# Start-up of the kernel: a new operand for the TensorE warm-up matmuls and an early activation-table load on ScalarE

A Trainium2 kernel in Tile, reviewed for correctness before it was run.

## The reference

~~~python
import math
import jax, jax.numpy as jnp
from jax import lax
import numpy as np
D_MODEL = 1024
BATCH = 1
SEQ = 256
DEPTH = 2
N_MIXERS = 2
HEAD_DIM = 64
A_Q_HEADS = D_MODEL // HEAD_DIM
A_KV_HEADS = A_Q_HEADS // 4
A_GROUP = A_Q_HEADS // A_KV_HEADS
WINDOW = 128
B_HEADS = D_MODEL // HEAD_DIM
BLOCK = 128
REL_BUCKETS = 32
REL_MAX_DIST = 128
D_FF = 2816
EPS = 1e-6
FORGET_BIAS_INIT = 2.0
N_A_LAYERS = (DEPTH + 1) // 2
N_B_LAYERS = DEPTH // 2
A_IN = (A_Q_HEADS + 2 * A_KV_HEADS) * HEAD_DIM
B_IN = 3 * B_HEADS * HEAD_DIM + B_HEADS
kernel_name = 'hybrid_swa_sink_fox_macaron_adaln'
def rmsnorm(x, g):
    xf = x.astype(jnp.float32)
    y = xf * lax.rsqrt(jnp.mean(xf * xf, axis=-1, keepdims=True) + EPS) * g.astype(jnp.float32)
    return y.astype(x.dtype)
def modulate(x, g, shift, scale):
    return rmsnorm(x, g) * (1 + scale[:, None, :]) + shift[:, None, :]
def swiglu(h, w13, w2):
    gate, up = jnp.split(h @ w13, 2, axis=-1)
    return (jax.nn.silu(gate) * up) @ w2
def rel_bucket(dist):
    n = jnp.maximum(dist, 0)
    max_exact = REL_BUCKETS // 2
    nf = jnp.maximum(n, 1).astype(jnp.float32)
    large = max_exact + (jnp.log(nf / max_exact) / math.log(REL_MAX_DIST / max_exact)
                         * (REL_BUCKETS - max_exact)).astype(jnp.int32)
    large = jnp.minimum(large, REL_BUCKETS - 1)
    return jnp.where(n < max_exact, n, large)
def swa_mixer(h, w_in, w_out, q_g, k_g, sink, rel_bias):
    B, S, _ = h.shape
    nblk = S // BLOCK
    proj = h @ w_in
    q, k, v = jnp.split(proj, [A_Q_HEADS * HEAD_DIM, (A_Q_HEADS + A_KV_HEADS) * HEAD_DIM], axis=-1)
    q = rmsnorm(q.reshape(B, S, A_KV_HEADS, A_GROUP, HEAD_DIM), q_g) * (HEAD_DIM ** -0.5)
    k = rmsnorm(k.reshape(B, S, A_KV_HEADS, HEAD_DIM), k_g)
    v = v.reshape(B, S, A_KV_HEADS, HEAD_DIM)
    pad = ((0, 0), (BLOCK, 0), (0, 0), (0, 0))
    kp = jnp.pad(k, pad)
    vp = jnp.pad(v, pad)
    qi = jnp.arange(BLOCK)[:, None] + BLOCK
    kj = jnp.arange(2 * BLOCK)[None, :]
    dist = qi - kj
    band = (dist >= 0) & (dist < WINDOW)
    bias = jnp.transpose(rel_bias[rel_bucket(dist)], (2, 0, 1)).astype(jnp.float32)
    bias = bias.reshape(A_KV_HEADS, A_GROUP, BLOCK, 2 * BLOCK)
    sink_f = sink.astype(jnp.float32).reshape(A_KV_HEADS, A_GROUP)[None, :, :, None]
    def block(i):
        start = i * BLOCK
        qb = lax.dynamic_slice_in_dim(q, start, BLOCK, axis=1)
        kb = lax.dynamic_slice_in_dim(kp, start, 2 * BLOCK, axis=1)
        vb = lax.dynamic_slice_in_dim(vp, start, 2 * BLOCK, axis=1)
        s = jnp.einsum('bqhgd,bkhd->bhgqk', qb, kb).astype(jnp.float32) + bias
        valid = band & (start - BLOCK + kj >= 0)
        s = jnp.where(valid, s, -jnp.inf)
        m = jnp.maximum(jnp.max(s, axis=-1), sink_f)
        p = jnp.exp(s - m[..., None])
        denom = jnp.sum(p, axis=-1) + jnp.exp(sink_f - m)
        p = p / denom[..., None]
        return jnp.einsum('bhgqk,bkhd->bqhgd', p.astype(vb.dtype), vb)
    out = lax.map(block, jnp.arange(nblk))
    out = jnp.moveaxis(out, 0, 1).reshape(B, S, A_Q_HEADS * HEAD_DIM)
    return out @ w_out
def fox_mixer(h, w_in, w_out, b_f, q_g, k_g):
    B, S, _ = h.shape
    nblk = S // BLOCK
    HD = B_HEADS * HEAD_DIM
    proj = h @ w_in
    q, k, v, fl = jnp.split(proj, [HD, 2 * HD, 3 * HD], axis=-1)
    q = rmsnorm(q.reshape(B, S, B_HEADS, HEAD_DIM), q_g) * (HEAD_DIM ** -0.5)
    k = rmsnorm(k.reshape(B, S, B_HEADS, HEAD_DIM), k_g)
    v = v.reshape(B, S, B_HEADS, HEAD_DIM)
    log_f = jax.nn.log_sigmoid(fl.astype(jnp.float32) + b_f.astype(jnp.float32))
    F = jnp.transpose(jnp.cumsum(log_f, axis=1), (0, 2, 1))
    kpos = jnp.arange(S)
    def block(i):
        start = i * BLOCK
        qb = lax.dynamic_slice_in_dim(q, start, BLOCK, axis=1)
        Fq = lax.dynamic_slice_in_dim(F, start, BLOCK, axis=2)
        s = jnp.einsum('bqhd,bkhd->bhqk', qb, k).astype(jnp.float32)
        s = s + Fq[..., None] - F[:, :, None, :]
        qpos = start + jnp.arange(BLOCK)
        s = jnp.where(kpos[None, :] <= qpos[:, None], s, -jnp.inf)
        p = jax.nn.softmax(s, axis=-1)
        return jnp.einsum('bhqk,bkhd->bqhd', p.astype(v.dtype), v)
    out = lax.map(block, jnp.arange(nblk))
    out = jnp.moveaxis(out, 0, 1).reshape(B, S, HD)
    return out @ w_out
def setup_inputs(seed: int = 0) -> dict:
    key = jax.random.key(seed)
    ks = jax.random.split(key, 20)
    D = D_MODEL
    def nrm(k, shape, s):
        return jax.random.normal(k, shape, jnp.float32) * s
    return {
        'x': nrm(ks[0], (BATCH, SEQ, D), 1.0),
        'c': nrm(ks[1], (BATCH, D), 1.0),
        'ada_w': nrm(ks[2], (DEPTH, D, 9 * D), 0.5 * D ** -0.5),
        'ada_b': nrm(ks[3], (DEPTH, 9 * D), 0.02),
        'norm_g': 1.0 + nrm(ks[4], (DEPTH, 3, D), 0.02),
        'ffn_w13': nrm(ks[5], (DEPTH, 2, D, 2 * D_FF), D ** -0.5),
        'ffn_w2': nrm(ks[6], (DEPTH, 2, D_FF, D), D_FF ** -0.5),
        'rel_bias': nrm(ks[7], (REL_BUCKETS, A_Q_HEADS), 0.5),
        'swa_w_in': nrm(ks[8], (N_A_LAYERS, D, A_IN), D ** -0.5),
        'swa_w_out': nrm(ks[9], (N_A_LAYERS, A_Q_HEADS * HEAD_DIM, D), (A_Q_HEADS * HEAD_DIM) ** -0.5),
        'swa_q_g': 1.0 + nrm(ks[10], (N_A_LAYERS, HEAD_DIM), 0.02),
        'swa_k_g': 1.0 + nrm(ks[11], (N_A_LAYERS, HEAD_DIM), 0.02),
        'swa_sink': nrm(ks[12], (N_A_LAYERS, A_Q_HEADS), 0.5),
        'fox_w_in': nrm(ks[13], (N_B_LAYERS, D, B_IN), D ** -0.5),
        'fox_w_out': nrm(ks[14], (N_B_LAYERS, B_HEADS * HEAD_DIM, D), (B_HEADS * HEAD_DIM) ** -0.5),
        'fox_b_f': FORGET_BIAS_INIT + nrm(ks[15], (N_B_LAYERS, B_HEADS), 0.1),
        'fox_q_g': 1.0 + nrm(ks[16], (N_B_LAYERS, HEAD_DIM), 0.02),
        'fox_k_g': 1.0 + nrm(ks[17], (N_B_LAYERS, HEAD_DIM), 0.02),
    }
def reference(x, c, ada_w, ada_b, norm_g, ffn_w13, ffn_w2, rel_bias,
              swa_w_in, swa_w_out, swa_q_g, swa_k_g, swa_sink,
              fox_w_in, fox_w_out, fox_b_f, fox_q_g, fox_k_g):
    B = x.shape[0]
    c_act = jax.nn.silu(c)
    for layer in range(DEPTH):
        mod = (c_act @ ada_w[layer] + ada_b[layer]).reshape(B, 3, 3, D_MODEL)
        h = modulate(x, norm_g[layer, 0], mod[:, 0, 0], mod[:, 0, 1])
        x = x + 0.5 * mod[:, 0, 2][:, None, :] * swiglu(h, ffn_w13[layer, 0], ffn_w2[layer, 0])
        h = modulate(x, norm_g[layer, 1], mod[:, 1, 0], mod[:, 1, 1])
        j = layer // N_MIXERS
        if layer % N_MIXERS == 0:
            y = swa_mixer(h, swa_w_in[j], swa_w_out[j], swa_q_g[j], swa_k_g[j], swa_sink[j], rel_bias)
        else:
            y = fox_mixer(h, fox_w_in[j], fox_w_out[j], fox_b_f[j], fox_q_g[j], fox_k_g[j])
        x = x + mod[:, 1, 2][:, None, :] * y
        h = modulate(x, norm_g[layer, 2], mod[:, 2, 0], mod[:, 2, 1])
        x = x + 0.5 * mod[:, 2, 2][:, None, :] * swiglu(h, ffn_w13[layer, 1], ffn_w2[layer, 1])
    return x
_drawn_inputs = setup_inputs
def setup_inputs(seed=0):
    import zlib
    import numpy as np
    out = dict(_drawn_inputs(seed))
    spreads = {}
    factors = {'norm_g': 7.525,
     'swa_q_g': 8.0,
     'swa_k_g': 8.0,
     'swa_sink': 32.004,
     'fox_b_f': 39.192,
     'fox_q_g': 8.0,
     'fox_k_g': 8.0}
    for name, (base, spread) in spreads.items():
        noise = np.random.default_rng([zlib.crc32(name.encode()), seed]).standard_normal(out[name].shape)
        drawn = base * np.exp(spread * noise) if base else spread * noise
        out[name] = __import__('jax').numpy.asarray(drawn.astype(out[name].dtype))
    for name, factor in factors.items():
        out[name] = (out[name] * factor).astype(out[name].dtype)
    return out
~~~

## The kernel before

This version passed the check below.

Parts that the change does not touch are left out, as marked.

~~~python
import bisect
import heapq
import math
import numpy as np
import concourse.bass as bass
import concourse.tile as tile
from concourse import bass_isa, mybir
F32 = mybir.dt.float32
F32R = mybir.dt.float32r
AF = mybir.ActivationFunctionType
ALU = mybir.AluOpType
PSUM = bass.MemoryType.PSUM
DRAM = bass.MemoryType.DRAM
P = 128
W = 1024
D = 1024
KT = D // P
S = 256
DFF = 2816
CH = 256
NST = 4
NCH = DFF // CH
HD = 64
NH = 16
BIG = 1.0e30
EPS = 1e-6
TAIL = 4
PACE = [(0.2, 0.6), (0.6, 1.5), (2.0, 2.75), (2.75, 3.4), (3.4, 3.98), (5.0, 5.95)]
WINDOW = 40e3
HOLD = 600.0
DMARG = 1368.476
BOTH = 1
AHEAD = (3, 3)
LAG = (3, 2)
NZ = 4
HOOK = (0, 0)
ALT = 800.0
EVAC = 8e3
SWITCH = 90.0
TABLE = 1283.0
NWARM = 48
TC = {}
def _pattern(side):
    r, group = [], None
    for w in side.replace("(", " ( ").replace(")", " ) ").split():
        if w == "(":
            group = []
        elif w == ")":
            r.append(group)
            group = None
        elif group is not None:
            group.append(w)
        else:
            r.append([w])
    return r
def _rearranged(cols, pattern, sizes):
    left, right = (_pattern(x)[1:] for x in pattern.split("->"))
    dims, names = [], []
    for g, n in zip(left, cols.shape):
        known = math.prod(sizes[a] for a in g if a in sizes)
        for a in g:
            dims.append(sizes.get(a, n // known))
            names.append(a)
    cols = cols.reshape(dims)
    order = [a for g in right for a in g]
    cols = cols.transpose([names.index(a) for a in order])
    size = dict(zip(names, dims))
    return cols.reshape([math.prod(size[a] for a in g) for g in right])
class Base:
    def __init__(self, pool, shape, dtype, tag, bufs, name):
        self.pool, self.shape, self.dtype, self.tag, self.bufs, self.name = pool, shape, dtype, tag, bufs, name
        self.tile, self.left, self.done, self.key, self.held = None, 0, 0.0, None, False
        self.writer, self.readers = {}, {}
        free = math.prod(shape[1:])
        self.grain = 1 if free <= 64 else 32
    def real(self):
        if self.tile is None:
            kw = {} if self.bufs is None else {"bufs": self.bufs}
            self.tile = self.pool.tile(self.shape, self.dtype, tag=self.tag, name=self.name, **kw)
        return self.tile
class View:
    def __init__(self, base, p, cols, steps):
        self.base, self.p, self.cols, self.steps = base, p, cols, steps
    @property
    def shape(self):
        return (self.p[1] - self.p[0], *self.cols.shape)
    def real(self):
        r = self.base.real()
        for f in self.steps:
            r = f(r)
        return r
    def _with(self, f, p=None, cols=None):
        return View(self.base, p or self.p, self.cols if cols is None else cols, self.steps + [f])
    def __getitem__(self, key):
        k = key if isinstance(key, tuple) else (key,)
        p = self.p
        if k[0] != slice(None):
            p = (self.p[0] + (k[0].start or 0), self.p[0] + k[0].stop)
        return self._with(lambda r: r[key], p, self.cols[k[1:]])
    def rearrange(self, pattern, **sizes):
        return self._with(lambda r: r.rearrange(pattern, **sizes), None, _rearranged(self.cols, pattern, sizes))
    def bitcast(self, dt):
        return self._with(lambda r: r.bitcast(dt))
    def unsqueeze(self, d):
        return self._with(lambda r: r.unsqueeze(d), None, np.expand_dims(self.cols, d - 1))
    def to_broadcast(self, shape):
        return self._with(lambda r: r.to_broadcast(shape), None, np.broadcast_to(self.cols, shape[1:]))
    def custom(self, f):
        return self._with(f)
    def cells(self):
        g = self.base.grain
        cc = {int(c) // g for c in np.unique(self.cols)}
        halves = [h for h in range(2) if self.p[0] < 64 * h + 64 and self.p[1] > 64 * h]
        return [(h, c) for h in halves for c in cc]
class Pool:
    def __init__(self, rec, real, bufs, psum=False):
        self.rec, self.real, self.bufs, self.psum = rec, real, bufs, psum
    def tile(self, shape, dtype, tag=None, name=None, bufs=None):
        b = Base(self.real, shape, dtype, tag or name, bufs, name)
        b.key = (id(self), b.tag)
        b.psum = self.psum
        self.rec.slots[b.key] = bufs or self.bufs
        self.rec.bases.append(b)
        cols = np.arange(math.prod(shape[1:])).reshape(shape[1:])
        return View(b, (0, shape[0]), cols, [])
class Op:
    __slots__ = ("eng", "emit", "dur", "deps", "succ", "bases", "due", "n", "wait", "ready", "start", "end",
                 "bytes", "at", "bg", "urgent", "alts", "paced", "port", "part", "group", "table", "filler")
class Engine:
    def __init__(self, rec, name, real):
        self.rec, self.name, self.real = rec, name, real
    def __getattr__(self, method):
        return lambda *a, **k: self.rec.add(self.name, self.real, method, a, k)
class Recorder:
    def __init__(self):
        self.ops, self.bases, self.slots, self.pe, self.releases = [], [], {}, 0.0, []
        self.bg, self.urgent, self.paced, self.marks, self.group = False, None, None, [], None
        self.filler = False
    def add(self, eng, real, method, a, k):
        out = k.get("out", a[0] if a else None)
        outs = [v for v in (out, k.get("accum_out")) if isinstance(v, View)]
        ins = [v for v in (*a[0 if "out" in k else 1:], *(v for n, v in k.items() if n not in ("out", "accum_out")))
               if isinstance(v, View)]
        o = Op()
        o.emit = self.call(real, method, a, k)
        o.start = None
        o.eng, o.deps, o.succ, o.n, o.bg, o.urgent, o.bytes = eng, {}, [], len(self.ops), self.bg, self.urgent, 0
        o.dur = self.cost(eng, method, out, ins, k, o)
        o.alts, o.port = {eng: (o.dur, o.emit)}, self.shares_port(eng, method, out, a, k)
        o.at, o.paced, o.group, o.part = self.pe, self.paced, self.group, None
        o.table, o.filler = None, self.filler
        if eng == "ACT" and method == "activation":
            o.table = a[2] if a[2] in (AF.Silu, AF.Exp, AF.Ln) else None
        if method == "matmul":
            for kind, v in (("rows", ins[0]), ("cols", outs[0])):
                if v.p[1] - v.p[0] == 64:
                    o.part = kind, v.p[0]
        if eng == "PE":
            self.pe += o.dur
        o.bases = list({id(v.base): v.base for v in outs + ins}.values())
        dep = lambda q: q is not None and q is not o and o.deps.__setitem__(q.n, q)
        for v in ins:
            b = v.base
            for c in v.cells():
                dep(b.writer.get(c))
                b.readers.setdefault(c, {})[eng] = o
            if b.psum and eng != "PE":
                dep(b.writer.get("pe"))
                b.readers.setdefault("pe", {})[eng] = o
        for v in outs:
            b = v.base
            for c in v.cells():
                dep(b.writer.get(c))
                for q in b.readers.pop(c, {}).values():
                    dep(q)
                b.writer[c] = o
            if b.psum and eng == "PE":
                dep(b.writer.get("pe"))
                for q in b.readers.pop("pe", {}).values():
                    dep(q)
                b.writer["pe"] = o
        for q in o.deps.values():
            q.succ.append(o)
        for b in o.bases:
            b.left += 1
        self.ops.append(o)
        return o
    @staticmethod
    def call(real, method, a, k):
        un = lambda v: v.real() if isinstance(v, View) else v
        return lambda: getattr(real, method)(*[un(v) for v in a], **{n: un(v) for n, v in k.items()})
    def also(self, o, engine, method, *a, **k):
        ins = [v for v in (*a[0 if "out" in k else 1:], *(v for n, v in k.items() if n not in ("out", "accum_out")))
               if isinstance(v, View)]
        dur = self.cost(engine.name, method, k.get("out", a[0] if a else None), ins, k, o)
        o.alts[engine.name] = dur, self.call(engine.real, method, a, k)
    @staticmethod
    def shares_port(eng, method, out, a, k):
        if eng == "POOL":
            return method not in ("memset", "dma_start")
        if eng != "DVE":
            return False
        n = sum(isinstance(v, View) and not v.base.psum for v in (k.get("in0"), k.get("in1")))
        return n == 2 or method in ("tensor_scalar", "tensor_copy") and not any(
            isinstance(v, View) and v.base.psum for v in (out, *a, k.get("in0")))
    @staticmethod
    def cost(eng, method, out, ins, k, o):
        n = out.cols.size if isinstance(out, View) else 1
        psum = any(v.base.psum for v in ins)
        if method == "dma_start":
            d = out if isinstance(out, View) else ins[0]
# ... lines 212 to 237 left out
    def run(self, window=None):
        LAT = {("PE", "PE"): 0, ("ACT", "ACT"): 60, ("DVE", "DVE"): 127, ("POOL", "DVE"): 60, ("POOL", "ACT"): 75,
# ... lines 240 to 252 left out
        for o in reversed(ops):
# ... lines 254 to 260 left out
            if o.eng != "PE" and any(b.psum for b in o.bases):
                due = min(due, o.at + EVAC)
            if o.urgent is not None:
                due = o.urgent
            o.due = due
        order = {}
# ... lines 267 to 277 left out
        def fits(o):
            need = {}
            for b in o.bases:
                if not b.held:
                    need[b.key] = need.get(b.key, 0) + 1
                    ahead = 0
                    for z in order[b.key]:
                        if z is b or ahead >= free[b.key]:
                            break
                        ahead += not z.held
                    if free[b.key] < ahead + need[b.key]:
                        return False
            return True
        engines = ("PE", "ACT", "POOL", "DVE", "SP")
        port = {"DVE": 0.0, "POOL": 0.0}
        avail = {e: [] for e in engines}
        busy = dict.fromkeys(engines, 0.0)
        events, flight, dma = [0.0], [], 0.0
        pending, done = [], []
        tick, active, cold = 0.0, 0.0, True
        low, group, last, table = 0, None, None, None
        pes = sorted((o for o in ops if o.eng == "PE" and not o.filler), key=lambda o: o.at)
        fillers = [o for o in ops if o.filler]
        for o in ops:
            o.wait, o.ready = len(o.deps), 0.0
            if not o.wait and not o.filler:
                heapq.heappush(pending, (0.0, o.n))
        def finish(o, t, end):
            o.start, o.end = t, end
            done.append(o)
            for b in o.bases:
                if not b.held:
                    b.held = True
                    free[b.key] -= 1
                    order[b.key].remove(b)
                b.left -= 1
                b.done = max(b.done, o.end)
                if not b.left:
                    heapq.heappush(self.releases, (b.done + 200, b.key))
                    heapq.heappush(events, b.done + 200)
            for s in o.succ:
                s.wait -= 1
                s.ready = max(s.ready, o.end + lat(o, s))
                if not s.wait and not s.filler:
                    heapq.heappush(pending, (s.ready, s.n))
                    heapq.heappush(events, s.ready)
        while len(done) < len(ops):
            if not events:
                raise RuntimeError("no instruction can be issued")
            t = heapq.heappop(events)
            while events and events[0] <= t:
                heapq.heappop(events)
            while pending and pending[0][0] <= t:
                o = ops[heapq.heappop(pending)[1]]
                for e in o.alts:
                    bisect.insort(avail[e], (o.due, o.n))
            while self.releases and self.releases[0][0] <= t:
                free[heapq.heappop(self.releases)[1]] += 1
            for e in engines:
                while busy[e] <= t:
                    pick = None
                    off = max(0.0, t - pes[low].at)
                    soon = [ops[n] for r, n in pending if r < t + 2600 and ops[n].eng == e] if HOLD and e != "PE" else ()
                    for i, (due, n) in enumerate(avail[e][:60]):
                        o = ops[n]
                        if e == "PE" and o.at > pes[low].at + window:
                            break
                        if o.bytes and e == "SP" and len(flight) >= 8 and flight[-8] > t:
                            break
                        if o.port and port["DVE" if e == "POOL" else "POOL"] > t:
                            continue
                        if e == "PE" and group is not None and o.group != group and any(
                                ops[m].group == group and fits(ops[m]) for _, m in avail[e]):
                            continue
                        if fits(o):
                            if e != o.eng:
                                dur = o.alts[e][0]
                                back = busy[o.eng] - t
                                for d2, n2 in avail[o.eng]:
                                    if n2 == n or back > 1e4:
                                        break
                                    back += ops[n2].dur
                                if t + dur > t + max(back, 0) + o.dur + ALT:
                                    continue
                            if any(p.ready < t + o.dur and p.due < o.due and p.due + off + HOLD < t + o.dur
                                   for p in soon):
                                break
                            pick = i
                            break
                    if pick is None and e == "PE" and fillers and fillers[0].wait == 0 and t >= fillers[0].ready:
                        o = fillers.pop(0)
                        busy[e] = t + o.dur * (2 if cold else 1)
                        active += busy[e] - t
                        heapq.heappush(events, busy[e])
                        finish(o, t, busy[e])
                        continue
                    if pick is None:
                        break
                    o = ops[avail[e].pop(pick)[1]]
                    if len(o.alts) > 1:
                        for z in o.alts:
                            if z != e:
                                avail[z].remove((o.due, o.n))
                        o.eng, (o.dur, o.emit) = e, o.alts[e]
                    o.start = t
                    busy[e] = t + o.dur
                    if e == "ACT" and o.table is not None:
                        if o.table != table:
                            busy[e] += TABLE
                        table = o.table
                    if e == "PE":
                        group = o.group
                        if (o.part and o.part[0]) != (last and last[0]):
                            busy[e] += SWITCH
                        last = o.part
                    if o.port and e in port:
                        port[e] = busy[e]
                    if e == "PE":
                        while t >= tick + 3413.3:
                            cold = active < 1400
                            active = 0.0
                            tick += 3413.3
                        if cold:
                            busy[e] += o.dur
                        active += busy[e] - t
                    o.end = busy[e]
                    if o.bytes:
                        dma = max(dma, t + 1100) + max(o.bytes / 400, 60)
                        o.end = dma + 2000 * (e == "POOL")
                        busy[e] = t + 470
                        if e == "SP":
                            flight.append(dma + 910)
                            heapq.heappush(events, dma + 910)
                    heapq.heappush(events, busy[e])
                    while low < len(pes) - 1 and pes[low].start is not None:
                        low += 1
                    finish(o, t, o.end)
        done.sort(key=lambda o: o.start)
        for o in done:
            o.emit()
        self.estimate = max(o.end for o in done)
def build(tc, nc, ap, out):
    from contextlib import ExitStack
    with ExitStack() as ctx:
        rec = Recorder()
        _build(ctx, rec, tc, nc, ap, out)
        with tc.manual_schedule():
            rec.run()
def _build(ctx, rec, tc, nc, ap, out):
    def pool(name, bufs, **kw):
        return Pool(rec, ctx.enter_context(tc.tile_pool(name=name, bufs=bufs, **kw)), bufs, kw.get("space") == PSUM)
    cp = pool("cp", 1)
    wp = pool("wp", 39)
    bp = pool("bp", 10)
    sp = pool("sp", 8)
    tp = pool("tp", 4)
    mp = pool("mp", 1)
    ps = pool("ps", 8, space=PSUM)
    dr = pool("dr", 1, space=DRAM)
    V, A, G = Engine(rec, "DVE", nc.vector), Engine(rec, "ACT", nc.scalar), Engine(rec, "POOL", nc.gpsimd)
    T, Q = Engine(rec, "PE", nc.tensor), Engine(rec, "SP", nc.sync)
    def psum():
        return ps.tile([P, 512], F32, tag="ps", name="ps")
    def pacc():
        return ps.tile([P, 512], F32, tag="ps", name="pa")
    gate = mp.tile([P, D], F32, name="gate")
    crow = gate[0:1]
    ones = cp.tile([P, P], F32, name="ones")
    G.memset(ones, 1.0)
    warm = psum()
    rec.filler = True
    for _ in range(NWARM):
        T.matmul(warm[:, 0:64], ones, ones[:, 0:64], start=True, stop=True)
    rec.filler = False
    rec.urgent = -60e3
    Q.dma_start(crow, ap["c"])
    rec.urgent = -50e3
    x = [cp.tile([P, D], F32, name=f"x{h}") for h in range(2)]
    for h in range(2):
        Q.dma_start(x[h], ap["x"][h])
    rec.urgent = None
    small = cp.tile([P, 232], F32, name="small")
    A.dma_start(small, ap["small"])
    colb = small[:, 0:144].rearrange("p (l s k) -> p l s k", l=2, s=9)
    gcol = small[:, 144:192].rearrange("p (s k) -> p s k", s=6)
    qkg = small[:, 192:196].rearrange("p (a b) -> p a b", a=2)
    sink = small[:, 196:212]
    bfb = small[:, 212:228]
    colb1 = cp.tile([P, 2, 3, KT], F32, name="colb1")
    ident = cp.tile([P, P], F32, name="ident")
    G.memset(ident, 0.0)
    G.affine_select(out=ident, in_=ident, pattern=[[-1, P]], compare_op=ALU.not_equal, fill=1.0, base=0,
                    channel_multiplier=1)
    mhalf = cp.tile([P, 8], F32, name="mhalf")
    G.memset(mhalf, -0.5)
    cmask = cp.tile([P, 2, P], F32, name="cmask")
    G.memset(cmask, 0.0)
    G.affine_select(out=cmask[:, 1, :], in_=cmask[:, 1, :], pattern=[[-1, P]], compare_op=ALU.is_ge, fill=-BIG, base=0,
                    channel_multiplier=1)
    rec.urgent = -60e3
    cb = cp.tile([P, D], F32, name="cb")
    for i in range(2):
        pc = psum()
        T.matmul(pc, ones[0:1, :], crow[:, i * 512 : i * 512 + 512], start=True, stop=True)
        A.activation(cb[:, i * 512 : i * 512 + 512], pc, AF.Silu)
    rec.urgent = None
    V.tensor_scalar(out=colb1, in0=colb.rearrange("p l (s m) k -> p l s m k", m=3).custom(lambda r: r[:, :, :, 1, :]),
                    scalar1=1.0, scalar2=None, op0=ALU.add)
    msink = cp.tile([P, NH], F32, name="msink")
    def small_inputs():
        V.tensor_scalar(out=qkg[:, :, 0], in0=qkg[:, :, 0], scalar1=HD ** -0.5, scalar2=None, op0=ALU.mult)
        V.tensor_scalar(out=msink, in0=sink, scalar1=-1.0, scalar2=None, op0=ALU.mult)
    def load(src):
        t = wp.tile([P, W], F32, tag="w", name="wraw")
        t = t[:, : src.shape[-1]]
        Q.dma_start(t, src)
        return t
    def split(raw):
        n = raw.shape[-1]
        hi = wp.tile([P, W], F32R, tag="w", name="whi")[:, :n]
        lo = wp.tile([P, W], F32R, tag="w", name="wlo")[:, :n]
        A.copy(hi, raw)
        V.tensor_tensor(out=lo, in0=raw, in1=hi.bitcast(F32), op=ALU.subtract)
        return hi, lo
    plan = []
    def piece(name, *idx):
        a = ap[name]
        for t in idx:
            a = a[t]
        plan.extend((name, a[t]) for t in range(a.shape[0]))
    def plan_ffn(l, f):
        for c in range(NCH):
            if l + f > 0:
                piece("w13b", 2 * l + f - 1, c)
            elif c >= NST:
                piece("w13a", c - NST)
            piece("w2", l, f, c)
    plan_ffn(0, 0)
    for g in range(4):
        piece("swin", g)
    piece("swout")
    plan_ffn(0, 1)
    plan_ffn(1, 0)
    piece("fwin0")
    for g in range(7):
        piece("fwin", g)
    piece("fwout")
    plan_ffn(1, 1)
    used = [0]
    def weights(name, n):
        pieces = plan[used[0] : used[0] + n]
        used[0] += n
        assert all(p[0] in name for p in pieces)
        return [split(load(p[1])) for p in pieces]
    def mm3(o, st, mv, start, stop):
        sh, sl = st
        mh, ml = mv
        T.matmul(o, sh, mh, start=start, stop=False)
        T.matmul(o, sh, ml, start=False, stop=False)
        T.matmul(o, sl, mh, start=False, stop=stop)
    def dot(raw, acc):
        V.scalar_tensor_tensor(out=raw, in0=raw, scalar=1.0, in1=cb, op0=ALU.mult, op1=ALU.mult, accum_out=acc)
    def new_mod():
        return [tp.tile([P, KT], F32, tag=f"mod{i}", name=f"mod{i}", bufs=2) for i in range(3)]
    def mod_finish(l, m, t, k=slice(0, KT)):
        if m % 3 != 1:
            V.tensor_tensor(out=t[:, k], in0=t[:, k], in1=colb[:, l, m, k], op=ALU.add)
        elif k.stop - k.start == 1:
            V.scalar_tensor_tensor(out=t[:, k], in0=t[:, k], scalar=colb1[:, l, m // 3, k],
                                   in1=gcol[:, 3 * l + m // 3, k], op0=ALU.add, op1=ALU.mult)
        else:
            V.tensor_tensor(out=t[:, k], in0=t[:, k], in1=colb1[:, l, m // 3, k], op=ALU.add)
            V.tensor_tensor(out=t[:, k], in0=t[:, k], in1=gcol[:, 3 * l + m // 3, k], op=ALU.mult)
    def ada(l, m, t):
        for k in range(KT):
            dot(load(ap["ada"][l, m, k]), t[:, k : k + 1])
            yield
        mod_finish(l, m, t)
        if m % 3 == 2:
            rec.paced = rec.paced[0], rec.paced[1], subs.index((l, m // 3)) + 0.05
            sc = dr.tile([KT, P], F32, name=f"gsc{l}{m}")
            pt = psum()
            T.transpose(pt[:KT, 0:P], t, ident)
            g = tp.tile([KT, P], F32, tag="grow", name="grow", bufs=1)
            A.copy(g, pt[:KT, 0:P])
            Q.dma_start(sc, g)
            row = sc.custom(lambda r: bass.AP(tensor=r.tensor, offset=r.offset, ap=[[0, P], [1, D]]))
            Q.dma_start(gate, row)
    def new_hT():
        return [[wp.tile([P, 4, S], F32R, tag="w", name=f"hT{i}{j}") for j in range(2)] for i in range(2)]
    def hTk(hT, k, tok):
        return hT[0][k // 4][:, k % 4, tok], hT[1][k // 4][:, k % 4, tok]
    def residual(h, accs, gs, dhs, n):
        for dh in dhs:
            for a in range(0, 512, n):
                c = slice(dh * 512 + a, dh * 512 + a + n)
                t = bp.tile([P, 512], F32, tag="b", name="t")[:, :n]
                V.scalar_tensor_tensor(out=t, in0=gate[:, c], scalar=gs, in1=accs[dh][:, a : a + n],
                                       op0=ALU.mult, op1=ALU.mult)
                V.tensor_tensor(out=x[h][:, c], in0=x[h][:, c], in1=t, op=ALU.add)
                yield c
    def rstd(h, first=False):
        ss = tp.tile([P, 2], F32, tag="ss", name="ss")
        for dh in range(2):
            c = slice(dh * 512, dh * 512 + 512)
            t = bp.tile([P, 512], F32, tag="b", name="t")
            o = A.activation(t, x[h][:, c], AF.Square, scale=1.0 / 32.0, accum_out=ss[:, dh : dh + 1])
            if first:
                rec.also(o, V, "scalar_tensor_tensor", out=t, in0=x[h][:, c], scalar=1.0 / 1024.0, in1=x[h][:, c],
                         op0=ALU.mult, op1=ALU.mult, accum_out=ss[:, dh : dh + 1])
        u = tp.tile([P, 1], F32, tag="u", name="u")
        V.tensor_scalar(out=u, in0=ss[:, 0:1], scalar1=ss[:, 1:2], scalar2=EPS, op0=ALU.add, op1=ALU.add)
        rs = tp.tile([P, 1], F32, tag="rs", name="rs")
        G.tensor_tensor(out=rs, in0=u, in1=mhalf[:, 0:1], op=ALU.pow)
        return rs
    def norm(h):
        rs = rstd(h)
        xn = []
        for dh in range(2):
            c = slice(dh * 512, dh * 512 + 512)
            t = bp.tile([P, 512], F32, tag="b", name="xn")
            V.tensor_scalar(out=t, in0=x[h][:, c], scalar1=rs, scalar2=None, op0=ALU.mult)
            xn.append(t)
        return xn
    def norm_T(h, xn, mod, hT):
        for dh in range(2):
            pt = psum()
            t = bp.tile([P, 512], F32, tag="b", name="hnat")
            for j in range(4):
                T.transpose(pt[:, j * P : j * P + P], xn[dh][:, j * P : j * P + P], ident)
            for j in range(4):
                k = 4 * dh + j
                jj = slice(j * P, j * P + P)
                if dh:
                    V.tensor_scalar(out=t[:, jj], in0=pt[:, jj], scalar1=mod[1][:, k : k + 1],
                                    scalar2=mod[0][:, k : k + 1], op0=ALU.mult, op1=ALU.add)
                else:
                    A.activation(t[:, jj], pt[:, jj], AF.Identity, scale=mod[1][:, k : k + 1],
                                 bias=mod[0][:, k : k + 1])
            tv = t.rearrange("p (a b) -> p a b", a=4)
            hi = hT[0][dh][:, :, h * P : h * P + P]
            lo = hT[1][dh][:, :, h * P : h * P + P]
            A.copy(hi, tv)
            V.tensor_tensor(out=lo, in0=tv, in1=hi.bitcast(F32), op=ALU.subtract)
    def start(hT):
        rs = [rstd(h, True) for h in range(2)]
        xT = []
        def transposed_x(g):
            t = wp.tile([P, 4, S], F32, tag="w", name="xT")
            for h in range(2):
                xn = bp.tile([P, 512], F32, tag="b", name="xn")
# ... lines 629 to 637 left out
        def modulated(k):
# ... lines 639 to 641 left out
            t = sp.tile([P, S], F32, tag="s", name="h0")
# ... lines 643 to 659 left out
    def ffn(l, f, hT, pre, nT, hook, last, nb=2, tail=TAIL):
        w13 = lambda c: weights("w13a" if l + f == 0 else "w13b", 4)
        def gated(pt):
            g = sp.tile([P, 256], F32, tag="s", name="sil")
            A.activation(g, pt[:, 0:256], AF.Silu)
            V.tensor_tensor(out=g, in0=g, in1=pt[:, 256:512], op=ALU.mult)
            return g
# ... lines 667 to 694 left out
        gTs = lambda: wp.tile([P, 2, 2, S], F32R, tag="w", name="gT")
        first = len(pre)
        if pre:
            for c in range(first):
                gT = gTs()
                rec.bg = True
                for h in range(2):
                    late.append((gated(pre[c][h]), h, gT))
# ... lines 703 to 747 left out
    def zeroed(n):
        vts.clear()
        for _ in range(n):
            t = wp.tile([P, W], F32R, tag="w", name="zeroed")
            G.memset(t.bitcast(F32).rearrange("p (a c) -> p a c", a=4)[:, :, HD : 2 * HD], 0.0)
            vts.append(t)
    def qk_norm(pj, nqk):
        sq = bp.tile([P, 512], F32, tag="b", name="sq")
        A.activation(sq[:, : nqk * HD], pj[:, : nqk * HD], AF.Square, scale=1.0 / 8.0)
        ss = tp.tile([P, 8], F32, tag="qss", name="qss")
        V.tensor_reduce(out=ss[:, :nqk], in_=sq[:, : nqk * HD].rearrange("p (a b) -> p a b", b=HD),
                        axis=mybir.AxisListType.X, op=ALU.add)
        rs = tp.tile([P, 8], F32, tag="qrs", name="qrs")
# ... lines 761 to 784 left out
    def scores(hp, qT, kT, maps, sinks):
# ... lines 786 to 796 left out
        for e in range(2):
            head = 2 * hp + e
            t = bp.tile([P, 386], F32, tag="b", name="t")
            nm = tp.tile([P, 2], F32, tag="nm", name="nm")
            den = tp.tile([P, 2], F32, tag="den", name="den")
# ... lines 802 to 818 left out
    def values(head, e, t, vt, po, OT):
# ... lines 820 to 822 left out
        PT = wp.tile([P, 2, 384], F32R, tag="w", name="PT")
# ... lines 824 to 830 left out
        if e == 1:
            hp = head // 2
            if hp % 4 == 0:
                for i in range(2):
                    OT[i].append(wp.tile([P, 4, S], F32R, tag="w", name=f"OT{i}"))
# ... lines 836 to 879 left out
    def swa_table():
        oh = bp.tile([32, 384], F32, tag="b", name="oh")
        Q.dma_start(oh, ap["onehot"])
        rb = tp.tile([32, NH], F32, tag="rb", name="rb", bufs=1)
        Q.dma_start(rb, ap["rel"])
        neg = bp.tile([NH, 384], F32, tag="b", name="neg")
        Q.dma_start(neg, ap["negmask"])
        pt = psum()
        T.matmul(pt[:NH, :384], rb, oh, start=True, stop=True)
        r = bp.tile([NH, 384], F32, tag="b", name="r")
        V.tensor_tensor(out=r, in0=pt[:NH, :384], in1=neg, op=ALU.add)
        sc = dr.tile([32, NH * 384], F32, name="relsc")
        Q.dma_start(sc.custom(lambda r: r.rearrange("b (h u) -> h b u", h=NH)), r.unsqueeze(1).to_broadcast([NH, 32, 384]))
        relsc.append(sc)
    def swa_maps():
        sc = relsc[0]
        M = []
        for g in range(4):
            m = wp.tile([P, 4, 256], F32, tag="w", name="relM")
# ... lines 899 to 905 left out
    def swa(hT, nT):
        OT = new_OT()
        M = []
        def group(g):
# ... lines 910 to 914 left out
            a, b = (wp.tile([P, W], F32R, tag="w", name="qkv") for _ in range(2))
            part = lambda t, c: t[:, c : c + 512].rearrange("p (i s) -> p i s", i=2)
            vt = vt_of(g)
            for h in range(2):
# ... lines 919 to 922 left out
                qn = sp.tile([P, 256], F32, tag="s", name="qn")
# ... lines 924 to 926 left out
                kn = sp.tile([P, 256], F32, tag="s", name="kn")
# ... lines 928 to 936 left out
            yield [(evac_qk(pq[:, p2 * 256 : p2 * 256 + 256], qkg[:, 0, 0:1], part((a, b)[p2], 0)), kT, vt)
                   for p2 in range(2)]
        attend(group, 4, lambda n: (M[n // 4][:, n % 4, 128:256], M[n // 4][:, n % 4, :]), OT, True, AHEAD[0], nT[1])
        return OT
    def fox_maps(fl):
        b16 = bfb.unsqueeze(1).to_broadcast([P, 2, NH])
        t16 = lambda n: tp.tile([P, 2, NH], F32, tag=n, name=n, bufs=1)
# ... lines 944 to 955 left out
        tri = bp.tile([P, 256], F32, tag="b", name="tri")
        Q.dma_start(tri, ap["tri"])
        pt = psum()
        T.matmul(pt[:, 0:16], tri[:, 0:128], lf[:, 0, :], start=True, stop=True)
        T.matmul(pt[:, 16:32], tri[:, 128:256], lf[:, 0, :], start=True, stop=False)
        T.matmul(pt[:, 16:32], tri[:, 0:128], lf[:, 1, :], start=False, stop=True)
        F = t16("F")
        V.tensor_copy(F, pt[:, 0:32].rearrange("p (a b) -> p a b", a=2))
        pt2 = psum()
        T.matmul(pt2[:NH, 0:256], lf[:, 0, :], tri, start=True, stop=True)
        pt3 = psum()
        T.matmul(pt3[:NH, 0:128], lf[:, 1, :], tri[:, 0:128], start=True, stop=True)
        nF = bp.tile([NH, 256], F32, tag="b", name="nF")
        nF1 = bp.tile([NH, 128], F32, tag="b", name="nF1")
# ... lines 970 to 972 left out
        sc = dr.tile([NH, 256], F32, name="foxsc")
        A.dma_start(sc, nF)
        M0, M1 = [], []
        for g in range(4):
            if g % 2 == 0:
                m0 = wp.tile([P, 8, P], F32, tag="w", name="M0")
                M0.append(m0)
            m = wp.tile([P, 4, 256], F32, tag="w", name="M1")
# ... lines 981 to 991 left out
    def fox(hT, nT):
        OT = new_OT()
        fl = tp.tile([P, 2, NH], F32, tag="fl", name="fl", bufs=1)
        M = []
        def group(j):
# ... lines 997 to 1001 left out
            a = wp.tile([P, W], F32R, tag="w", name="qk")
            part = lambda c: a[:, c : c + 512].rearrange("p (i s) -> p i s", i=2)
            vt = vt_of(j)
            for h in range(2):
# ... lines 1006 to 1011 left out
                qn = sp.tile([P, 256], F32, tag="s", name="qn")
# ... lines 1013 to 1061 left out
def _layout(inputs):
# ... lines 1063 to 1104 left out
    a["onehot"], a["negmask"] = onehot, neg
    a["tri"] = np.concatenate([np.triu(np.ones((P, P), np.float32)), np.ones((P, P), np.float32)], axis=1)
    return {k: np.ascontiguousarray(v) for k, v in a.items()}
def kernel(**inputs):
# ... lines 1109 to 1112 left out
    aps = {n: nc.dram_tensor(f"in_{n}", a.shape, mybir.dt.from_np(a.dtype), kind="ExternalInput").ap()
           for n, a in arrays.items()}
    out = nc.dram_tensor("out_y", (2, P, D), F32, kind="ExternalOutput").ap()
# ... lines 1116 to 1120 left out
~~~

## The change

The change makes the PE warm-up denser. Instead of 48 small fp32 matmuls on `ones`, it issues 12 full-bank float32r matmuls on a zeroed scratch tile, which fill idle PE time while the first DMAs are in flight. It also issues a one-column Silu activation at the highest urgency, so that the activation-table load happens before `cb` needs it. Results of the model are not meant to change, because neither `warm` nor `tb` is read.

~~~diff
--- before.py
+++ after.py
@@ -37,9 +37,9 @@
 ALT = 800.0
 EVAC = 8e3
 SWITCH = 90.0
 TABLE = 1283.0
-NWARM = 48
+NWARM = 12
 TC = {}
 def _pattern(side):
     r, group = [], None
     for w in side.replace("(", " ( ").replace(")", " ) ").split():
@@ -444,12 +444,17 @@
     crow = gate[0:1]
     ones = cp.tile([P, P], F32, name="ones")
     G.memset(ones, 1.0)
     warm = psum()
+    wz = wp.tile([P, 512], F32R, tag="w", name="wz")
+    G.memset(wz.bitcast(F32), 0.0)
     rec.filler = True
     for _ in range(NWARM):
-        T.matmul(warm[:, 0:64], ones, ones[:, 0:64], start=True, stop=True)
+        T.matmul(warm, wz[:, 0:P], wz, start=True, stop=True)
     rec.filler = False
+    rec.urgent = -70e3
+    tb = cp.tile([P, 1], F32, name="tb")
+    A.activation(tb, ones[:, 0:1], AF.Silu)
     rec.urgent = -60e3
     Q.dma_start(crow, ap["c"])
     rec.urgent = -50e3
     x = [cp.tile([P, D], F32, name=f"x{h}") for h in range(2)]
~~~

## The check

The check is the build for the chip, then a run in the instruction-level simulator with its race detector on. The run must end, and the outputs must be finite and agree with the reference within bounds. The ways it can end:

A. it passes
B. a data race: two accesses to the same memory (SBUF, PSUM or DRAM) that nothing orders, a PSUM bank conflict among them
C. a semaphore race: a wait that different increments can meet, or an increment or clear that is not ordered with a wait and can change what the wait sees
D. deadlock or hang: instructions wait on each other for ever, whether the build finds the cycle, the simulator stops, or the run times out
E. NaN or inf turns up in an output or on the way
F. wrong values: finite, but they differ from the reference by more than the check allows
G. a read of memory that was never written or still holds another tile's data, or an access out of bounds
H. the build refuses the kernel: no space, an operand or instruction that the hardware rules do not allow, or a check of the builder such as low-precision accumulation
I. the chip stops the program with an error

## The review, before the run

**`wz`, writer and readers.** `G.memset(wz.bitcast(F32), 0.0)` writes all 512 columns on 128 partitions. The fillers read `wz[:, 0:P]` and `wz`, both inside that range, so no unwritten byte reaches the PE. The recorder registers the memset as writer of every cell and each filler as depending on it. Emission sorts by `o.start`, so the memset is traced before the fillers and Tile adds the POOL-to-PE wait. Safe.

**`warm`.** The output grows from 64 to 512 fp32 columns, which is exactly one 2 KiB bank (the Trainium skill's PSUM page gives that limit). The tile is `[P, 512]`. Each filler has `start=True, stop=True`, all are on PE in order, and nobody reads the bank. The next owner of the slot waits for its release. Safe.

**`tb` and `ones`.** `tb` is a fresh `cp` tag, written once by ACT and never read. `ones[:, 0:1]` comes from the existing memset, and the recorder makes that a dependence. `ones` is never rewritten. `rec.urgent` is set to `-70e3` and then back to `-60e3`, so the flag does not leak. Silu is already used for `cb`.

**Slots of tag "w".** `wz` takes one of 39 slots until the twelfth filler ends. The memset goes through `fits`. Fillers skip `fits`, but by then `wz.held` is true, so only `warm` is taken unchecked, as before. `order` keeps a PSUM place for `warm` against later tiles.

The bad case is `wz` refused for lack of "w" slots while later PSUM users wait for `warm`. It needs at least 39 unheld "w" tiles ahead of `wz` in `order` that also cannot drain. At t=0 all 39 are free and the memset depends on nothing. The early `ada` raws drain through `dot`, which needs only `cb`, and the `pc` banks feeding `cb` are urgent. No cycle is visible, though the code that sorts `order` is left out.

**Filler progress.** No event is pushed when a filler becomes ready. Any later event with PE idle starts the first one; each filler pushes `busy[e]`, and the PE-to-PE latency is 0, so the rest follow. "no instruction can be issued" is not reachable this way.

**float32r rule at build.** This place deserves the least trust. The matmul operand is a float32r tile whose only writer is a memset through an F32 view. If the builder wants float32r operands produced as float32r, this could be refused. The precedent is `zeroed`, which does `G.memset(t.bitcast(F32)...)` on float32r tiles in the version that passed. The difference is that those tiles presumably also get float32r writes in their other columns, while `wz` gets none. A check that refuses any F32 writer would already have refused `zeroed`; only an unusual "at least one rounding writer" rule would separate the two. Zero is exact in either format.

**SBUF space.** `wp` is 39×4096 = 159744 bytes per partition, `bp` 20480, `sp` 8192, `gate` 4096, and the visible `cp` tiles about 15.5 KB. With about 2.5 KB for `tp`, the sum is near 210.5 KB. The Trainium skill's SBUF page gives about 208 KiB usable, which is 212992 bytes. `tb` adds one small padded slot and `wz` adds none, so it should fit, although the margin is only around 2 KB and some tiles are hidden.

**Shapes.** Stationary is 128×128, moving is 128×512, output is 128×512. Bare tiles are passed as operands elsewhere (`T.matmul(pc, ...)`, `rb`, `oh`).

**Numerics.** PE accumulation order within a bank is pinned by `writer["pe"]`. A shifted schedule can change only which engine computes the first `rstd`, a rounding-level difference. `self.pe` shifts by the fillers' total cost, which moves due times but not data dependences.

Chances: A 87%, B 1%, C 1%, D 2%, E 0.5%, F 1%, G 1%, H 6%, I 0.5%.

Forecast: A

## The result

The version passed the check.

## An earlier try

An earlier version of this change was refused by the build:

~~~text
AssertionError: memset: ap has dtype dt.float32r, which MEMSET cannot write (the compiler back end fails NEFF generation with NCC_IXCG864, an ISA check); memset a float32 bitcast of the access pattern instead, ap.bitcast(dt.float32), which fills it with the constant's float32 bits (a float32r matmul truncates the low 12 mantissa bits of whatever the tile holds)
  line 1122, in kernel: build(tc, nc, aps, out)
  line 425, in build: rec.run()
  line 417, in run: o.emit()
  line 191, in <lambda>: return lambda: getattr(real, method)(*[un(v) for v in a], **{n: un(v) for n, v in k.items()})
~~~

From that version to this one:

~~~diff
--- before.py
+++ after.py
@@ -440,19 +440,19 @@
         return ps.tile([P, 512], F32, tag="ps", name="ps")
     def pacc():
         return ps.tile([P, 512], F32, tag="ps", name="pa")
     gate = mp.tile([P, D], F32, name="gate")
     crow = gate[0:1]
     ones = cp.tile([P, P], F32, name="ones")
     G.memset(ones, 1.0)
     warm = psum()
     wz = wp.tile([P, 512], F32R, tag="w", name="wz")
-    G.memset(wz, 0.0)
+    G.memset(wz.bitcast(F32), 0.0)
     rec.filler = True
     for _ in range(NWARM):
         T.matmul(warm, wz[:, 0:P], wz, start=True, stop=True)
     rec.filler = False
     rec.urgent = -70e3
     tb = cp.tile([P, 1], F32, name="tb")
     A.activation(tb, ones[:, 0:1], AF.Silu)
     rec.urgent = -60e3
     Q.dma_start(crow, ap["c"])
~~~

## Which parts matter

Each of these was run through the same check:

- the change without its part at lines 41 to 41 (from `NWARM = 48`) of the kernel before: passed the check
- the change without its part at lines 448 to 452 (from `rec.filler = True`) of the kernel before: passed the check

## Why

Three runs passed: the full change, the change with `NWARM` left at 48, and the change without its second part (12 of the old matmuls, no `wz`, no `tb`). One earlier try was refused. The three passes show that neither the filler count nor the new operand, filled as it is now, upsets the build, the ordering or the numbers.

**The float32r operand.** This is the only place where a run failed. The earlier try wrote `G.memset(wz, 0.0)`, and the build stopped with "memset: ap has dtype dt.float32r, which MEMSET cannot write". The present line is `G.memset(wz.bitcast(F32), 0.0)`. It is the only line that differs between the two versions, so it decides that outcome.

The message itself recommends the float32 bitcast. It adds that a float32r matmul truncates the low 12 mantissa bits of whatever the tile holds, and zero loses nothing by that. The pass shows that a float32r tile whose only writer is an F32 memset is accepted as stationary and moving operand.

**Coverage of `wz`.** The memset writes all of the `[P, 512]` tile. The fillers read `wz[:, 0:P]` and `wz`. A memset of only the first 128 columns would have left 384 columns unwritten, and the moving operand reads them. That slip was not run.

**Order of memset and fillers.** `add` records the memset as writer of every cell of `wz`, and each filler gets it as a dependence. In `run`, a filler is taken only when `fillers[0].wait == 0 and t >= fillers[0].ready`, and `ready` is at least the memset's end plus `lat(o, s)`, whose code is left out. Emission follows `done.sort(key=lambda o: o.start)`, so the memset is traced first. Tile then supplies the wait between POOL and PE.

**The PSUM bank.** The output is now all of `warm`, 512 fp32 columns, which is one 2 KiB bank. Every filler uses `start=True, stop=True`, runs on PE and is chained through `b.writer["pe"]`. No other engine reads `warm`. A wider output would not fit one matmul; that was not run.

**Slots.** `wz` holds one of the 39 "w" slots from its memset until the last filler. Fillers skip `fits`, but `wz` is then already held by its memset. `warm` is taken without the check, as in the kernel before. The run with 48 of the larger fillers passed too, so holding `wz` and `warm` over 48 fillers did not stop the schedule either.

**`tb`.** It has its own `cp` slot and a single writer. That writer reads `ones[:, 0:1]` after the memset of `ones`, which is recorded as its dependence. Its urgency of `-70e3` is replaced on the next setting, `rec.urgent = -60e3`, so no later instruction inherits it.

**Numbers.** Nothing that reaches the output reads `warm`, `wz` or `tb`. The change can reach the results only through the schedule, for instance through the engine that computes the first `rstd`, which `rec.also` leaves open.

**Not settled.** The pass does not say how much SBUF is left, nor how far the schedule moved. The matmul cost and the code that fills `order` are among the lines left out. No run separated `wz` from `tb`.

## On a chip

A pass shows ordering and values, not that the warm-up works. The Trainium skill's page on TensorE says that the clock rises after about 3.4 µs of sustained activity in a free-running window, and nothing shown says how 12 float32r matmuls on zeros count towards it. Whether the early Silu hides the table load is not shown by any run here.

## The review in hindsight

The forecast was right. The deciding step was the one on the float32r operand: "A check that refuses any F32 writer would already have refused `zeroed`". It named the place that deserved the least trust, and the earlier try failed at the memset of that tile, in its form without the bitcast, though over what MEMSET can write and not over the operand rule that the review weighed. The review reached the answer from a precedent in code that had passed, without the build message.

Its remaining worry, a rule that wants at least one float32r writer, is now answered: `wz` has only an F32 memset and was accepted. The steps on coverage of `wz`, the single bank and filler progress agree with the pass.

One sentence claims more than the printed code can carry: "A shifted schedule can change only which engine computes the first `rstd`". It holds for the printed uses of `rec.also`; other alternatives could stand in lines left out.

## What to carry to other kernels

When a scratch operand moves to float32r, look at how it is filled: the build refuses a memset on a float32r access pattern and accepts one on its float32 bitcast. The message adds that the matmul truncates the low 12 mantissa bits, so check that a constant other than zero survives that. Check that the fill covers every column that either the stationary or the moving operand reads, and that the widened output still fits one 2 KiB PSUM bank. A fill idiom already used in a version that passed is good evidence for the same idiom in new code.
